# A change to a kernel

A Trainium2 kernel in Tile. Each change is traced through the code before it is run; then its result is given, and at the end why.

## The inputs

From the reference program:

~~~python
D_MODEL = 2048
BATCH = 1
SEQ = 256
DEPTH = 1
A_HEADS = 8
A_HEAD_DIM = 128
A_WIDTH = A_HEADS * A_HEAD_DIM
MOBA_BLOCK = 256
MOBA_TOPK = 3
MOBA_QBLOCK = 64
R_HEADS = 4
R_QK_DIM = 256
R_V_DIM = 512
R_QK_WIDTH = R_HEADS * R_QK_DIM
R_V_WIDTH = R_HEADS * R_V_DIM
R_CHUNK = 256
_FF_RAW = -(-8 * D_MODEL // 3)
D_FF = -(-_FF_RAW // 256) * 256
EPS = 1e-6
SEQ_ALIGN = 256
GLA_HEADS = 4
GLA_DK = 128
GLA_DV = 256
GLA_RANK = 16
GLA_TAU = 16.0
GLA_CHUNK = 64
DIFF_HEADS = 4
DIFF_DQK = 128
DIFF_DV = 2 * DIFF_DQK
Q_BLOCK = 128
D_FF_2 = 5632
CONV_W = 3
GLA_QK = GLA_HEADS * GLA_DK
GLA_V = GLA_HEADS * GLA_DV
DIFF_QK = DIFF_HEADS * 2 * DIFF_DQK
DIFF_V = DIFF_HEADS * DIFF_DV
MIX_WIDTH = GLA_V + DIFF_V
IN_SPLITS = (GLA_QK, GLA_QK, GLA_V, GLA_V, GLA_RANK, DIFF_QK, DIFF_QK, DIFF_V)
IN_COLS = sum(IN_SPLITS)
_drawn_inputs = setup_inputs
def setup_inputs(seed=0):
    out = dict(first_inputs(seed))
    for name, value in second_inputs(seed + 1).items():
        if name != "x":
            out[name + "_2"] = value
    return out
def setup_inputs(seed=0):
    import zlib
    import numpy as np
    out = dict(_drawn_inputs(seed))
    spreads = {}
    factors = {'q_norm': 8.0, 'k_norm': 8.0, 'b_alpha_2': 3.052, 'lambda_q1_2': 8.0, 'conv_b_2': 5.383}
    for name, (base, spread) in spreads.items():
        noise = np.random.default_rng([zlib.crc32(name.encode()), seed]).standard_normal(out[name].shape)
        drawn = base * np.exp(spread * noise) if base else spread * noise
        out[name] = __import__('jax').numpy.asarray(drawn.astype(out[name].dtype))
    for name, factor in factors.items():
        out[name] = (out[name] * factor).astype(out[name].dtype)
    return out
~~~

## The kernel

This version passes the check below. Parts that the changes do not touch are left out, as marked.

~~~python
import math
from collections import deque
from contextlib import ExitStack
import numpy as np
import concourse.bass as bass
import concourse.tile as tile
from concourse import bacc, mybir
from concourse.bass_utils import run_bass_kernel_spmd
F32 = mybir.dt.float32
F32R = mybir.dt.float32r
BF16 = mybir.dt.bfloat16
AF = mybir.ActivationFunctionType
ALU = mybir.AluOpType
AX = mybir.AxisListType
P = 128
S = 256
D = 2048
KT = D // P
EPS = 1e-6
FF = 5632
NG = FF // 512
PARTS = ((0, 6), (6, NG))
A_HEADS = 8
R_HEADS = 4
G_HEADS = 4
D_HEADS = 4
LEVELS = (1, 2, 4, 8, 16, 32, 64)
NEG = -1.0e30
SC128 = 128 ** -0.5
SLOTS = 15
LEAD_DMA = 6
LEAD_SPLIT = 3
RAW_BUFS = 4
PART_BUFS = 4
ACC_BUFS = 4
M_BUFS = 4
class Sched:
    def __init__(self, nc, wpool, blocks, room, roomy):
# ... lines 39 to 41 left out
        self.raw, self.parts = {}, {}
# ... lines 43 to 45 left out
        self.work = (deque(), deque())
        self.pre, self.post = [], []
        self.ended = deque()
    def later(self, n, fn):
        self.timed.append((self.now + n, fn))
    @staticmethod
    def cuts(block, n):
        return [slice(0, n)] if block else [slice(0, n // 2), slice(n // 2, n)]
    def load(self, upto):
        while self.n_dma <= min(upto, len(self.blocks) - 1):
            src = self.blocks[self.n_dma]
            n = src.shape[1]
            raw = self.wp.tile([P, 1024], F32, name="wraw", tag="wraw", bufs=RAW_BUFS)
# ... lines 59 to 64 left out
    def split(self, upto):
        nc = self.nc
        if self.hold is not None:
            upto = min(upto, self.hold)
        while self.n_split <= min(upto, len(self.blocks) - 1):
            self.load(self.n_split)
            n = self.blocks[self.n_split].shape[1]
            raw = self.raw.pop(self.n_split)
            if self.n_split in self.roomy:
                both = self.room([P, 2, 1024], F32R, name="wparts")
                hi, lo = both[:, 0], both[:, 1]
            else:
                hi = self.wp.tile([P, 1024], F32R, name="whi", tag="whi", bufs=PART_BUFS)
                lo = self.wp.tile([P, 1024], F32R, name="wlo", tag="wlo", bufs=PART_BUFS)
            for c in self.cuts(self.n_split, n):
                nc.scalar.activation(hi[:, c], raw[:, c], AF.Copy)
                nc.vector.tensor_tensor(lo[:, c], raw[:, c], hi[:, c].bitcast(F32), op=ALU.subtract)
                if self.n_split == 0:
                    self.between()
            self.parts[self.n_split] = (hi, lo)
            self.n_split += 1
    def advance(self, g):
        where = next(g, None)
        if where == "pre":
            self.pre.append(g)
        elif where == "post":
            self.post.append(g)
    def take(self, n=1):
        pre, self.pre = self.pre, []
# ... lines 94 to 98 left out
        post, self.post = self.post, []
# ... lines 100 to 104 left out
    def end(self, banks, cond, fn, *args):
        self.ended.append((banks, cond, fn, args))
    def drain(self, most=0):
        while self.ended:
            banks, cond, fn, args = self.ended[0]
            if not cond():
                if sum(e[0] for e in self.ended) <= most:
                    return
                if not self.step():
                    assert self.timed
                    self.run_timed()
                continue
            self.ended.popleft()
            g = fn(*args)
            if g is not None:
                self.advance(g)
    def run_timed(self):
        self.now += 1
        due = [f for n, f in self.timed if n <= self.now]
        self.timed = deque((n, f) for n, f in self.timed if n > self.now)
        for f in due:
            f()
    def tick(self):
        self.run_timed()
        self.step()
    def step(self):
        some = False
        for w in self.work:
            while w:
                try:
                    next(w[0])
                    some = True
                    break
                except StopIteration:
                    w.popleft()
        return some
    def flush(self):
        self.drain()
        while self.timed or self.pre or self.post:
            for g in [*self.pre, *self.post]:
                (self.pre if g in self.pre else self.post).remove(g)
                self.advance(g)
            self.run_timed()
def body(ctx, tc, A, out):
    nc = tc.nc
    cst = ctx.enter_context(tc.tile_pool(name="cst", bufs=1))
    big = ctx.enter_context(tc.tile_pool(name="big", bufs=SLOTS))
    wpool = ctx.enter_context(tc.tile_pool(name="wpool", bufs=1))
    tmp = ctx.enter_context(tc.tile_pool(name="tmp", bufs=1))
    ps = ctx.enter_context(tc.tile_pool(name="ps", bufs=1, space=bass.MemoryType.PSUM))
    ctx.enter_context(tc.manual_schedule())
    def slot(shape, dt=F32, name="slot"):
        return big.tile(shape, dt, name=name, tag="T8", bufs=SLOTS)
    def t256(name):
        return tmp.tile([P, S], F32, name=name, tag="u", bufs=6)
    def t384(name):
        return tmp.tile([P, 384], F32, name=name, tag="v", bufs=5)
    def t512(name):
        return tmp.tile([P, 512], F32, name=name, tag="w", bufs=7)
    def small(n, name, bufs=2):
        return tmp.tile([P, n], F32, name=name, tag=name, bufs=bufs)
    def mtile():
        return ps.tile([P, 512], F32, name="m", tag="m", bufs=M_BUFS)
    def acc_tile():
        return ps.tile([P, 512], F32, name="acc", tag="acc", bufs=ACC_BUFS)
    late = []
    def const(name, queue=None):
        src = A[name]
        t = cst.tile(list(src.shape), F32, name="c_" + name, tag="c_" + name)
        if queue is None:
            late.append((t, src))
        else:
            queue.dma_start(t, src)
        return t
    def copy(out, in_, scale=None):
        if scale is None:
            nc.scalar.activation(out, in_, AF.Copy)
        else:
            nc.scalar.activation(out, in_, AF.Identity, scale=scale)
    def tt(out, a, b, op):
        nc.vector.tensor_tensor(out, a, b, op=op)
    def ts(out, a, s, op):
        nc.vector.tensor_scalar(out, a, s, None, op0=op)
    def stt(out, a, s, b, op0, op1):
        nc.vector.scalar_tensor_tensor(out, a, s, b, op0=op0, op1=op1)
    def split(hi, lo, src, scale=None):
        copy(hi, src, scale)
        if scale is None:
            tt(lo, src, hi.bitcast(F32), ALU.subtract)
        else:
            stt(lo, src, scale, hi.bitcast(F32), ALU.mult, ALU.subtract)
    def halves(dst, src, scale=None):
        split(dst[:, 0], dst[:, 1], src, scale)
    def total(out, acc):
        t = tmp.tile([P, S], F32, name="t", tag="t", bufs=2)
        copy(t, acc[:, S:])
        tt(out, acc[:, :S], t, ALU.add)
    def pairs(ap, n=2):
        return ap.rearrange("p (a b) -> p a b", a=n)
    xin = [slot([P, 8, S], name="xin") for _ in range(2)]
    g_mix = const("norm_mix", nc.scalar)
    ident = const("ident")
    relm = const("relm")
    gains = {n: const(n) for n in ("norm_ffn", "attn_pre_norm_2", "ffn_pre_norm_2", "gla_norm_2", "diff_norm_2",
                                   "qk_norm", "lams", "conv_w_2", "conv_b_2")}
    ones = cst.tile([P, P], F32, name="ones")
    nc.vector.memset(ones, 1.0)
    warm = cst.tile([P, 1], F32, name="warm")
    nc.scalar.activation(warm, ones[:, 0:1], AF.Square)
    neghalf = cst.tile([P, 32], F32, name="neghalf")
    nc.vector.memset(neghalf, -0.5)
    junk = cst.tile([P, 512], BF16, name="junk")
    tasks = []
    def yes():
        return True
    def chunks(nk, per):
        return [list(range(k, min(k + per, nk))) for k in range(0, nk, per)]
    def T(arr, f, rhs, evac, when=yes):
        Ts([(arr, f)], rhs, [evac], when)
    def Ts(of, rhs, evacs, when=yes):
        ks = chunks(KT, 8)
        blks = [arr[f, :, c[0] * P:(c[-1] + 1) * P] for c in ks for arr, f in of]
        tasks.append(("T", blks, (ks, rhs, evacs, when)))
    def V(arr, g, lhs, evac, cs=range(KT // 2), when=yes, apart=()):
        blks = [arr[g, c].rearrange("p a b -> p (a b)") for c in cs]
        tasks.append(("V", blks, ([(2 * c, 2 * c + 1) for c in cs], lhs, evac, when, apart)))
    def W(arr, order, lhs, evac, evac_tile, hooks):
        order = list(order)
        blks = [arr[h, n] for h in range(2) for n in range(len(order) // 4)]
        tasks.append(("W", blks, (order, lhs, evac, evac_tile, hooks)))
    def C(fn):
        tasks.append(("C", [], fn))
    st = {}
    class Norm:
        def __init__(self, name, n, dim=D):
            self.name, self.n, self.dim = name, n, dim
            self.ready = False
            self.part = cst.tile([P, 2, n], F32, name="p_" + name)
            self.r = cst.tile([P, 2], F32, name="r_" + name)
        def feed(self, src, k, i, out=None):
            n = src.shape[-1]
            nc.scalar.activation(junk[:, :n] if out is None else out, src, AF.Square,
                                 accum_out=self.part[:, k, i:i + 1])
        def close(self, k=None):
            ms = small(2, "ms")
            if k is None:
                nc.vector.tensor_reduce(ms, self.part, axis=AX.X, op=ALU.add)
                root(self.r, ms, self.dim)
            else:
                nc.vector.tensor_reduce(ms[:, :1], self.part[:, k], axis=AX.X, op=ALU.add)
                root(self.r[:, k:k + 1], ms[:, :1], self.dim)
        def spread(self):
            m = bcast(self.r)
            self.bc = tmp.tile([P, S], F32, name="rbc", tag="rbc", bufs=1)
            copy(self.bc, m[:, :S])
            self.ready = True
    def root(out, ms, dim):
        nc.vector.tensor_scalar(ms, ms, 1.0 / dim, EPS, op0=ALU.mult, op1=ALU.add)
        nc.gpsimd.tensor_tensor(out, ms, neghalf[:, :ms.shape[-1]], op=ALU.pow)
    nx, n1, n2, nm, n3, nf = [Norm(n, c) for n, c in (("x", 1), ("x1", 4), ("x2", 4), ("m", 5), ("x3", 4), ("f", 5))]
    def bcast(col2):
        m = mtile()
        for k in range(2):
            nc.tensor.transpose(m[:, k * P:(k + 1) * P], col2[:, k:k + 1].to_broadcast([P, P]), ident)
        return m
    def new_h(key, n=4):
        st[key] = [None] * n
        st[("due", key)] = deque()
    def h_tile(key, f):
        if st[key][f // 4] is None:
            st[key][f // 4] = slot([P, 4, 2, S], F32R, name=key)
        return st[key][f // 4][:, f % 4]
    def make(key, f):
        due = st[("due", key)]
        while due and due[0][0] <= f:
            due.popleft()[1]()
    def step_of(key, f, fn, wait):
        entry = (f, fn)
        due = st[("due", key)]
        due.append(entry)
        def run():
            while any(e is entry for e in due):
                due.popleft()[1]()
        q.later(wait, run)
    def rhs_of(key, ahead=3):
        def rhs(k):
            make(key, k + ahead)
            return st[key][k // 4][:, k % 4]
        return rhs
    def turn(m, srcs, j, n=2):
        for i in range(n):
            for k, src in enumerate(srcs):
                nc.tensor.transpose(m[:, (i * len(srcs) + k) * P:][:, :P], src[:, (n * j + i) * P:][:, :P], ident)
    def turned(key, f0, srcs, use=None, then=None, gain=None, wait=2):
        def part(j):
            def fn():
                m = mtile()
                turn(m, srcs, j)
                f = f0 + 2 * j
                if use is not None:
                    use(f, m)
                    return
                h_tile(key, f)
                dst = st[key][f // 4][:, f % 4:f % 4 + 2]
                if gain is None:
                    split(dst[:, :, 0], dst[:, :, 1], pairs(m))
                else:
                    for i in range(2):
                        halves(dst[:, i], m[:, i * S:(i + 1) * S], gain(f + i))
            return fn
        for j in range(2):
            step_of(key, f0 + 2 * j, part(j), wait + j)
            if then is not None:
                step_of(key, f0 + 2 * j, lambda f=f0 + 2 * j: then(f), wait + j + 1)
    def cols(g, n=512):
        return slice(g * n, (g + 1) * n)
    hx1 = rhs_of("hx1")
    def alloc(key, shape, n=None, dt=F32):
        def fn():
            st[key] = slot(shape, dt, name=key) if n is None else [slot(shape, dt, name=key) for _ in range(n)]
        C(fn)
    st["qks"] = None
    def qk_evac(key, f, base):
        def evac(acc):
            y = st[key][:, f]
            total(y, acc)
            yield "post"
            sq = tmp.tile([P, S], F32, name="sq", tag="sq", bufs=2)
            nc.scalar.activation(sq, y, AF.Square)
            def stats():
                if st["qks"] is None:
                    st["qks"] = mtile()
                for k in range(2):
                    c = base + 2 * f + k
                    nc.tensor.matmul(st["qks"][:, c:c + 1], sq[:, k * P:(k + 1) * P], ones[:, 0:1],
                                     start=True, stop=True)
            q.later(1, stats)
        return evac
    def raw_evac(key, f):
        return lambda acc: total(st[key][:, f], acc)
    alloc("qa", [P, 8, S])
    alloc("ka", [P, 8, S])
    for f in range(8):
        T(A["w_qa"], f, hx1, qk_evac("qa", f, 0))
    for f in range(8):
        T(A["w_ka"], f, hx1, qk_evac("ka", f, 16))
    def attention():
        yield
        yield
        r = nx.r
        r2 = small(2, "r2")
        tt(r2, r, r, ALU.mult)
        f32t = small(32, "qkf", 1)
        ms = small(32, "qkm", 1)
        tt(pairs(ms, 16), pairs(st["qks"][:, :32], 16), r2[:, None, :].to_broadcast([P, 16, 2]), ALU.mult)
        root(f32t, ms, 128)
        gqk = small(1, "gqk", 1)
        stt(gqk, gains["qk_norm"][:, 0:1], SC128, gains["qk_norm"][:, 1:2], ALU.mult, ALU.mult)
        yield
        yield
        tt(pairs(f32t, 16), pairs(f32t, 16), r[:, None, :].to_broadcast([P, 16, 2]), ALU.mult)
        yield
        st["oa"] = [slot([P, 4, 2, S], F32R, name="oa") for _ in range(2)]
        for h in range(A_HEADS):
            m = bcast(f32t[:, 16 + 2 * h:18 + 2 * h])
            kh = t256("kh")
            stt(kh, st["ka"][:, h], gqk, m[:, :S], ALU.mult, ALU.mult)
            yield
            p, rs = yield from softmax_rows(st["qa"][:, h], kh, f32t[:, 2 * h:2 * h + 2], -(2.0 ** -(h + 1)))
            ts(p[:, :P], p[:, :P], rs[:, 0:1], ALU.mult)
            ts(p[:, P:], p[:, P:], rs[:, 1:2], ALU.mult)
            yield
            pt = transpose_rows(p)
            while ("va", h // 4) not in st:
                yield
            yield
            m = mtile()
            va = st["va"]
            nc.tensor.matmul(m[:, :S], va[:, 0, h * P:(h + 1) * P], pt[:, :S], start=True, stop=False)
            nc.tensor.matmul(m[:, P:S], va[:, 1, h * P:(h + 1) * P], pt[:, S:], start=False, stop=True)
            halves(st["oa"][h // 4][:, h % 4], m[:, :S])
            yield
    def softmax_rows(qT, kT, fq, slope):
        m = mtile()
        nc.tensor.matmul(m[:, :P], qT[:, :P], kT[:, :P], start=True, stop=True)
        nc.tensor.matmul(m[:, P:384], qT[:, P:], kT, start=True, stop=True)
        s = t384("s")
        copy(s[:, :P], m[:, :P], fq[:, 0:1])
        copy(s[:, P:], m[:, P:384], fq[:, 1:2])
        stt(s, relm, slope, s, ALU.mult, ALU.add)
        nmx = small(2, "nmx")
        nc.vector.tensor_reduce(nmx[:, 0:1], s[:, :P], axis=AX.X, op=ALU.max, negate=True)
        nc.vector.tensor_reduce(nmx[:, 1:2], s[:, P:], axis=AX.X, op=ALU.max, negate=True)
        yield
        sums = small(2, "sums", 4)
        nc.scalar.activation(s[:, :P], s[:, :P], AF.Exp, bias=nmx[:, 0:1], accum_out=sums[:, 0:1])
        nc.scalar.activation(s[:, P:], s[:, P:], AF.Exp, bias=nmx[:, 1:2], accum_out=sums[:, 1:2])
        rs = small(2, "rs", 4)
        nc.vector.reciprocal(rs, sums)
        return s, rs
    def transpose_rows(p):
        m = mtile()
        nc.tensor.transpose(m[:, :P], p[:, :P], ident)
        nc.tensor.transpose(m[:, P:S], p[:, P:S], ident)
        nc.tensor.transpose(m[:, S:384], p[:, S:384], ident)
        pt = t384("pt")
        copy(pt, m[:, :384])
        return pt
    C(lambda: q.work[0].append(attention()))
    alloc("va", [P, 2, 1024])
    def v_evac(key, g, norm):
        def evac(accs):
            for k in range(2):
                copy(st[key][:, k, cols(g)], accs[k], norm.r[:, k:k + 1])
            yield "pre"
            yield "pre"
            st[(key, g)] = True
        return evac
    for g in range(2):
        V(A["w_va"], g, hx1, v_evac("va", g, nx))
    alloc("qr", [P, 8, S])
    alloc("kr", [P, 8, S])
    for f in range(8):
        T(A["w_qr"], f, hx1, raw_evac("qr", f))
    for f in range(8):
        T(A["w_kr"], f, hx1, raw_evac("kr", f))
    def vr_evac(g):
        def evac(accs):
            if g % 2 == 0:
                st[f"vr{g // 2}"] = slot([P, 2, 2, 512], name="vr")
            dst = st[f"vr{g // 2}"][:, g % 2]
            for k in range(2):
                sm = small(1, "vsum", 4)
                nc.scalar.activation(dst[:, k], accs[k], AF.Identity, scale=nx.r[:, k:k + 1], accum_out=sm)
                mean = small(1, "vmean", 4)
                ts(mean, sm, 1.0 / 512, ALU.mult)
                ts(dst[:, k], dst[:, k], mean, ALU.subtract)
            yield "pre"
            yield "pre"
            st[("vr", g)] = True
        return evac
    zr = cst.tile([P, R_HEADS, 2], F32, name="zr")
# ... lines 447 to 488 left out
    def gr_evac(g):
        def evac(accs):
            sg = []
            for k in range(2):
                sg.append(t512("sg"))
                nc.scalar.activation(sg[k], accs[k], AF.Silu, scale=nx.r[:, k:k + 1])
            yield "pre"
            for k in range(2):
                stt(sg[k], st["z"][k][:, cols(g)], zr[:, g, k:k + 1], sg[k], ALU.mult, ALU.mult)
            turned("orr", 4 * g, sg, wait=1)
        return evac
# ... lines 500 to 502 left out
    def gate_evac(key, func, n):
        def evac(accs):
            st[key] = [t512("gate") for _ in range(2)]
            for k in range(2):
                nc.scalar.activation(st[key][k], accs[k], func, scale=n.r[:, k:k + 1])
        return evac
    def attn_out(accs):
        for k in range(2):
            tt(st["sa"][k], accs[k], st["sa"][k], ALU.mult)
    def ret_out(g):
        def evac(accs):
            sa, sr = st.pop("sa"), st.pop("sr")
            for k in range(2):
                tt(sr[k], accs[k], sr[k], ALU.mult)
                tt(sr[k], sr[k], sa[k], ALU.add)
            turned("mg", 4 * g, sr)
        return evac
# ... lines 520 to 525 left out
    def load_x1():
        st["x1"] = [slot([P, D], name="x1") for _ in range(2)]
        for k in range(2):
            nc.gpsimd.dma_start(st["x1"][k], A["x_rows"][k])
        new_h("hx2")
    def row_add(key, g, norm, gain):
        def evac(accs):
            xs = [st["x1"][k][:, cols(g)] for k in range(2)]
            for k in range(2):
                tt(xs[k], accs[k], xs[k], ALU.add)
            if norm is None:
                return
            yield "pre"
            for k in range(2):
                norm.feed(xs[k], k, g)
            turned(key, 4 * g, xs, gain=lambda f: gains[gain][:, f:f + 1], wait=1)
            if g == 3:
                q.later(1, norm.close)
        return evac
# ... lines 545 to 547 left out
    def ffn_u(j, n):
        def evac(accs):
            sg = st.pop("gate")
            for k in range(2):
                stt(sg[k], accs[k], n.r[:, k:k + 1], sg[k], ALU.mult, ALU.mult)
            turned("act", 4 * j, sg)
        return evac
    for a, b in PARTS:
        C(lambda n=b - a: new_h("act", n))
        for j in range(a, b):
            V(A["w_f1"], j, rhs_of("hx2"), gate_evac("gate", AF.Silu, n1))
            V(A["w_f1"], NG + j, rhs_of("hx2"), ffn_u(j - a, n1))
        if a:
            C(lambda: new_h("hx3"))
        for g in range(4):
            V(A["w_f1o"], g, lambda k, a=a: rhs_of("act")(k - 4 * a),
              row_add("hx3", g, n2 if a else None, "attn_pre_norm_2"), cs=range(2 * a, 2 * b))
    C(lambda: q.later(2, n2.spread))
    hx3 = rhs_of("hx3")
    def scaled_evac(key, f, n):
        def evac(acc):
            y = st[key][:, f]
            total(y, acc)
            tt(y, y, n.bc, ALU.mult)
        return evac
    def ga_evac(acc):
        g = t256("gaT")
        total(g, acc)
        tt(g, g, n2.bc, ALU.mult)
        nc.vector.memset(g[32:33, :], 1.0)
        st["gaT"] = g
        q.work[0].append(gla_scores())
    def gla_scores():
        lmr = slot([P, 12, P], name="lmr")
        nc.gpsimd.dma_start(lmr, A["lm"])
        mk = slot([P, 12, P], name="mk")
        nc.gpsimd.dma_start(mk[:, :8], A["mk"])
        up = mk[:, 8:].rearrange("p a b -> p (a b)")
        nc.gpsimd.dma_start(up, A["w_alpha_up_2"])
        yield
        lm = slot([P, 12, P], F32R, name="lm")
        copy(lm, lmr)
        la = slot([P, 2, 2, 512], F32R, name="la")
        z = [t512("z") for _ in range(2)]
        e = slot([P, 2, 512], name="e")
        for k in range(2):
            m = mtile()
            nc.tensor.matmul(m, st["gaT"][:, k * P:(k + 1) * P], up, start=True, stop=True)
            copy(z[k], m)
            nc.scalar.activation(e[:, k], m, AF.Abs)
            yield
        nc.scalar.activation(e, e, AF.Exp, scale=-1.0)
        yield
        yield
        nc.scalar.activation(e, e, AF.Ln, bias=ones[:, 0:1])
        yield
        yield
        for k in range(2):
            stt(z[k], z[k], 0.0, e[:, k], ALU.min, ALU.subtract)
            yield
            copy(la[:, 0, k], z[k])
            tt(la[:, 1, k], z[k], la[:, 0, k].bitcast(F32), ALU.subtract)
            yield
        st["sct"] = slot([P, G_HEADS, 384], name="sct")
        while "gqk_done" not in st:
            yield
        for h in range(G_HEADS):
            qT, kT = st["gqk"][:, h], st["gqk"][:, 4 + h]
            hs = slice(h * P, (h + 1) * P)
            E = slot([P, 8, S], name="E")
# ... lines 618 to 627 left out
            for lev in range(len(LEVELS) + 3):
                if lev == 0:
                    cur = (qT, kT)
                elif lev <= len(LEVELS):
                    ql, kl = t256("Ql"), t256("Kl")
                    nc.gpsimd.tensor_tensor(kl, E[:, lev - 1], kT, op=ALU.mult)
                    tt(ql, E[:, lev - 1], qT, ALU.mult)
                    cur = (ql, kl)
                elif lev == len(LEVELS) + 1:
                    ql = t256("Ql")
                    tt(ql[:, :P], E[:, 7, :P], kT[:, :P], ALU.mult)
                    tt(ql[:, P:], E[:, 7, P:], qT[:, P:], ALU.mult)
                    cur = (ql, None)
                if prev is not None:
                    m = mtile()
                    if prev[1] is None:
                        nc.tensor.matmul(m[:, :P], prev[0][:, :P], prev[0][:, P:], start=True, stop=True)
                        nc.scalar.activation(st["sct"][:, h, P:S], m[:, :P], AF.Copy, scale=SC128)
                    else:
                        for k in range(2):
                            ks = slice(k * P, (k + 1) * P)
                            nc.tensor.matmul(m[:, ks], prev[1][:, ks], prev[0][:, ks], start=True, stop=True)
                        mv = pairs(m[:, :S])
                        mask = mk[:, lev - 1][:, None, :].to_broadcast([P, 2, P])
                        dst = pairs(st["sct"][:, h, :], 3)[:, 0:3:2]
                        if lev == 1:
                            tt(dst, mv, mask, ALU.mult)
                        else:
                            x = pairs(t256("Ex"))
                            tt(x, mv, mask, ALU.mult)
                            tt(dst, dst, x, ALU.add)
                prev = cur
                yield
    alloc("gqk", [P, 8, S])
    Ts([(A["w_ga2"], 0), (A["w_gqk"], 0)], hx3, [ga_evac, scaled_evac("gqk", 0, n2)], when=lambda: n2.ready)
    for f in range(1, 8):
        T(A["w_gqk"], f, hx3, scaled_evac("gqk", f, n2))
    def gqk_done():
        st["gqk_done"] = True
    C(gqk_done)
    alloc("dq", [P, 8, S])
    for f in range(8):
        T(A["w_dq"], f, hx3, raw_evac("dq", f))
    alloc("dk", [P, 8, S])
    for f in range(8):
        T(A["w_dk"], f, hx3, scaled_evac("dk", f, n2))
    def diff():
        pr = small(2, "lamp", 1)
        tt(pr, gains["lams"][:, 0:2], gains["lams"][:, 2:4], ALU.mult)
        yield
        m = mtile()
        nc.tensor.matmul(m[:, :2], ones, pr, start=True, stop=True)
        le = small(2, "lame", 1)
        nc.scalar.activation(le, m[:, :2], AF.Exp)
        nlam = small(1, "nlam", 1)
        lam0 = 0.8 - 0.6 * math.exp(0.0)
        stt(nlam, le[:, 1:2], -lam0, le[:, 0:1], ALU.add, ALU.subtract)
        rsc = small(2, "rsc", 1)
        ts(rsc, n2.r, SC128, ALU.mult)
        dg = small(2, "dg", 1)
        ts(dg, gains["diff_norm_2"], 1.0 - lam0, ALU.mult)
        new_h("ob", 2)
        yield
        for h in range(D_HEADS):
            slope = -(2.0 ** (-8.0 * (h + 1) / D_HEADS))
            pp = []
            for c in range(2):
                pp.append((yield from softmax_rows(st["dq"][:, 2 * h + c], st["dk"][:, 2 * h + c], rsc, slope)))
                yield
            (p1, rs1), (p2, rs2) = pp
            ts(rs2, rs2, nlam, ALU.mult)
            for sl, k in ((slice(0, P), 0), (slice(P, 384), 1)):
                ts(p1[:, sl], p1[:, sl], rs1[:, k:k + 1], ALU.mult)
                stt(p1[:, sl], p2[:, sl], rs2[:, k:k + 1], p1[:, sl], ALU.mult, ALU.add)
            yield
            pt = transpose_rows(p1)
            yield
            while ("dv", h // 2) not in st:
                yield
            m = rows_of(pt, st["dv"], h)
            o = t512("o2")
            nc.vector.tensor_copy(o, m)
            rstd = small(2, "rstd")
            yield from row_stats(m, rstd)
            yield
            for k in range(2):
                copy(o[:, cols(k, S)], o[:, cols(k, S)], rstd[:, k:k + 1])
            yield
            m = mtile()
            turn(m, [o[:, :S], o[:, S:]], 0)
            for e in range(2):
                halves(h_tile("ob", 2 * h + e), m[:, cols(e, S)], dg[:, e:e + 1])
            yield
        st["ob_done"] = True
    def rows_of(pt, v, h):
        m = mtile()
        c = slice(h * S, (h + 1) * S)
        nc.tensor.matmul(m[:, :S], pt[:, :P], v[:, 0, c], start=True, stop=True)
        nc.tensor.matmul(m[:, S:], pt[:, P:S], v[:, 0, c], start=True, stop=False)
        nc.tensor.matmul(m[:, S:], pt[:, S:], v[:, 1, c], start=False, stop=True)
        return m
    def row_stats(m, out):
        ss = small(2, "ss")
        for k in range(2):
            nc.scalar.activation(junk[:, :S], m[:, cols(k, S)], AF.Square, accum_out=ss[:, k:k + 1])
        yield
        root(out, ss, 256)
    def gla_out():
        st["og"] = slot([P, 2, 1024], name="og")
        hr = small(2, "hr", 1)
        ts(hr, n2.r, 0.5, ALU.mult)
        st["hr"] = hr
        for h in range(G_HEADS):
            while ("gv", h // 2) not in st:
                yield
            m = rows_of(st["sct"][:, h], st["gv"], h)
            nc.vector.tensor_copy(st["og"][:, :, cols(h, S)], pairs(m))
            yield from row_stats(m, zr[:, h])
            yield
            tt(zr[:, h], zr[:, h], hr, ALU.mult)
            st[("og", h)] = True
            yield
    C(lambda: q.work[1].append(diff()))
    alloc("dv", [P, 2, 1024])
    for g in range(2):
        V(A["w_dv"], g, hx3, v_evac("dv", g, n2))
    alloc("gv", [P, 2, 1024])
    C(lambda: q.work[0].append(gla_out()))
    for g in range(2):
        V(A["w_gv"], g, hx3, v_evac("gv", g, n2))
    def gg_evac(g):
        def evac(accs):
            th = [t512("th") for _ in range(2)]
            for k in range(2):
                nc.scalar.activation(th[k], accs[k], AF.Tanh, scale=st["hr"][:, k:k + 1])
            yield "pre"
            for k in range(2):
                stt(th[k], th[k], 1.0, accs[k], ALU.add, ALU.mult)
                for i in range(2):
                    h = 2 * g + i
                    stt(th[k][:, cols(i, S)], th[k][:, cols(i, S)], zr[:, h, k:k + 1], st["og"][:, k, cols(h, S)],
                        ALU.mult, ALU.mult)
            turned("og_hl", 4 * g, th, gain=lambda f: gains["gla_norm_2"][:, f % 2:f % 2 + 1], wait=1)
        return evac
    C(lambda: new_h("og_hl", 2))
    for g in range(2):
        V(A["w_gg"], g, hx3, gg_evac(g), when=lambda g=g: ("og", 2 * g + 1) in st)
    def all_mixed():
        q.drain()
        while "ob_done" not in st:
            assert q.step()
        st["mm"] = [slot([P, D], name="mm") for _ in range(2)]
        st["post"] = slot([P, D], name="post")
        nc.gpsimd.dma_start(st["post"], A["attn_post_norm_2"])
        new_h("hx4")
    C(all_mixed)
    og_hl = rhs_of("og_hl")
    def mixed(k):
        return og_hl(k) if k < 8 else st["ob"][k // 4 - 2][:, k % 4]
    def mix_part(acc, k, i, c):
        nm.feed(acc, k, i)
        tt(st["mm"][k][:, c], acc, st["post"][:, c], ALU.mult)
    def wo2_evac(g):
        def evac(accs):
            for k in range(2):
                mix_part(accs[k], k, g, cols(g))
        return evac
    MIX = [*range(8, 16), *range(8)]
    for g in range(3):
        V(A["w_o_2"], g, mixed, wo2_evac(g), cs=[4, 5, 6, 7, 0, 1, 2, 3])
    def wo2_last(accs):
        for k in range(2):
            mix_part(accs[k][:, :S], k, 3, cols(6, S))
    def wo2_tile(k):
        def evac(acc):
            mix_part(acc[:, :S], k, 4, cols(7, S))
            nm.close(k)
        return evac
    def x4_row(k, g):
        x, y = [st[n][k][:, cols(g)] for n in ("x1", "mm")]
        stt(x, y, nm.r[:, k:k + 1], x, ALU.mult, ALU.add)
        n3.feed(x, k, g)
    def x4_turn(k, g):
        m = mtile()
        turn(m, [st["x1"][k][:, cols(g)]], 0, 4)
        for i in range(4):
            f = 4 * g + i
            halves(h_tile("hx4", f)[:, :, cols(k, P)], m[:, cols(i, P)], gains["ffn_pre_norm_2"][:, f:f + 1])
    def hooks(*fns):
        return [[(lambda f=f, a=a: f(*a)) for f, *a in row] for row in fns]
    W(A["w_o_2s"], MIX, mixed, wo2_last, wo2_tile, hooks(
        [(x4_row, 0, 0)], [(x4_row, 0, 1), (x4_turn, 0, 0)], [(x4_row, 0, 2), (x4_turn, 0, 1)],
        [(x4_row, 0, 3), (x4_turn, 0, 2)]))
    after = hooks([(x4_turn, 0, 3), (x4_row, 1, 0)], [(x4_row, 1, 1), (x4_turn, 1, 0)],
                  [(x4_row, 1, 2), (x4_turn, 1, 1)], [(x4_row, 1, 3), (x4_turn, 1, 2)],
                  [(x4_turn, 1, 3), (n3.close,)])
    cw, cb = gains["conv_w_2"], gains["conv_b_2"]
    def scaled(name, accs, n):
        y = [t512(name) for _ in range(2)]
        for k in range(2):
            copy(y[k], accs[k], n.r[:, k:k + 1])
        return y
    def conv(f0):
        def use(f, m):
            c = t512("cv")
            st[("cv", f)] = c
            f += f0
            for i in range(2):
                y, x = c[:, cols(i, S)], m[:, cols(i, S)]
                nc.scalar.activation(y, x, AF.Identity, scale=cw[:, 2, f + i:f + i + 1], bias=cb[:, f + i:f + i + 1])
                stt(y[:, 1:], x[:, :S - 1], cw[:, 1, f + i:f + i + 1], y[:, 1:], ALU.mult, ALU.add)
                stt(y[:, 2:], x[:, :S - 2], cw[:, 0, f + i:f + i + 1], y[:, 2:], ALU.mult, ALU.add)
        return use
    def gelu(f):
        c = st[("cv", f)]
        nc.scalar.activation(c, c, AF.Gelu_apprx_tanh)
    def gated(f, m):
        make("conv", f)
        c = st[("cv", f)]
        tt(c, m, c, ALU.mult)
    def act_split(f):
        h_tile("act", f)
        dst = st["act"][f // 4][:, f % 4:f % 4 + 2]
        split(dst[:, :, 0], dst[:, :, 1], pairs(st.pop(("cv", f))))
    def f2_evac(key, j, use, then):
        def evac(accs):
            turned(key, 4 * j, scaled("ab", accs, n3), use, then)
        return evac
    def f_out(g, part):
        def evac(accs):
            for k in range(2):
                y = st["ff"][k][:, cols(g)]
                if part == 0:
                    copy(y, accs[k])
                else:
                    out_sum(accs[k], k, g, cols(g))
            if part:
                yield "pre"
                for k in range(2):
                    out_gain(k, cols(g))
        return evac
    def out_sum(acc, k, i, c):
        y = st["ff"][k][:, c]
        tt(y, acc, y, ALU.add)
        nf.feed(y, k, i)
    def out_gain(k, c):
        y = st["ff"][k][:, c]
        tt(y, y, st["post"][:, c], ALU.mult)
    def f_last(accs):
        for k in range(2):
            out_sum(accs[k][:, :S], k, 3, cols(6, S))
        for k in range(2):
            out_gain(k, cols(6, S))
    def out_row(k, g):
        x, y = [st[n][k][:, cols(g)] for n in ("x1", "ff")]
        stt(y, y, nf.r[:, k:k + 1], x, ALU.mult, ALU.add)
        nc.sync.dma_start(out[k][:, cols(g)], y)
    def f_tile(k):
        def evac(acc):
            out_sum(acc[:, :S], k, 4, cols(7, S))
            nf.close(k)
            out_gain(k, cols(7, S))
            if k:
                for g in range(4):
                    out_row(k, g)
        return evac
    hx4 = lambda k: st["hx4"][k // 4][:, k % 4]
    def act_row(k):
        return st["act"][k // 4][:, k % 4]
    def start_ff():
        st["ff"] = [slot([P, D], name="ff") for _ in range(2)]
        st["post"] = slot([P, D], name="post")
        nc.gpsimd.dma_start(st["post"], A["ffn_post_norm_2"])
    for a, b in PARTS:
        C(lambda n=b - a: (new_h("act", n), new_h("conv", 0)))
# ... lines 903 to 917 left out
    def load_xin(n=1):
        for f in [next(loads) for _ in range(n)]:
            nc.sync.dma_start(xin[f // 8][:, f % 8:f % 8 + 2], A["x"][:, f:f + 2])
    def split_x(n):
        for f in [next(hxs) for _ in range(n)]:
            halves(h_tile("hx1", f), xin[f // 8][:, f % 8], g_mix[:, f:f + 1])
# ... lines 924 to 928 left out
    q.load(LEAD_DMA - 1)
    for i, (t, src) in enumerate(late):
        q.later(i + 2, lambda t=t, src=src: nc.sync.dma_start(t, src))
    q.between = lambda: split_x(4)
    q.split(0)
    split_x(2)
    q.split(1)
    split_x(6)
    def x_stats():
        xr = [slot([P, D], name="xr") for _ in range(2)]
        for k in range(2):
            nc.gpsimd.dma_start(xr[k], A["x_rows"][k])
            yield
        for k in range(2):
            yield
            yield
            nx.feed(xr[k], k, 0, out=xr[k])
        yield
        nx.close()
    q.work[0].append(x_stats())
    def row_products(accs, parts, ks, lhs, toks, n, first, last):
        hi, lo = parts
        for k in toks:
            for i, kk in enumerate(ks):
                x = lhs(kk)[:, :, k * P:(k + 1) * P]
                w = slice(i * n, (i + 1) * n)
                b, e = first and i == 0, last and i == len(ks) - 1
                nc.tensor.matmul(accs[k], x[:, 0], hi[:, w], start=b, stop=False)
                nc.tensor.matmul(accs[k], x[:, 1], hi[:, w], start=False, stop=False)
                nc.tensor.matmul(accs[k], x[:, 0], lo[:, w], start=False, stop=e)
    def by_tiles(ks, accs, lhs, n, first, last, hook, between=None):
        kept = []
        q.hold = q.pos + len(ks) - 1
        for t in range(2):
            for i, kk in enumerate(ks):
                if t == 0:
                    kept += q.take()
                row_products(accs, kept[i], kk, lhs, [t], n, first and i == 0, last and i == len(ks) - 1)
                if t:
                    q.hold += 1
# ... lines 969 to 977 left out
    for kind, blks, what in tasks:
# ... lines 979 to 1016 left out
        else:
# ... lines 1018 to 1027 left out
            ends = [evac_tile(k) for k in range(2)]
            by_tiles(quads, [r[:, :S] for r in rows], src, S, True, True,
                     lambda t, i: hook[i] if t else (), lambda t: ends[t](rows[t]))
    q.flush()
    assert not any(q.work) and not q.timed and not q.pre and not q.post
def _consts():
    i = np.arange(S)
    rel = i[:, None] - i[None, :]
    relm = np.where(rel >= 0, rel, -NEG).astype(np.float32)
    relm = np.concatenate([relm[:P, :P], relm[P:]], axis=1)
    decay = np.zeros((P, R_HEADS, 384), np.float32)
    for h in range(R_HEADS):
        lg = math.log(1.0 - 2.0 ** (-5.0 - h))
        d = np.where(rel >= 0, np.exp(lg * np.maximum(rel, 0)), 0.0) * 256 ** -0.5
        decay[:, h, :S] = d.T[:P]
        decay[:, h, S:] = d.T[P:, P:]
    t = np.arange(P)
    lm = np.zeros((P, 12, P), np.float32)
    mk = np.zeros((P, 8, P), np.float32)
    mk[:, 0] = np.eye(P) * SC128
    for n, L in enumerate(LEVELS):
        blk = t // L
        odd = blk % 2 == 1
        start, end = blk * L, blk * L + L - 1
        for c in range(P):
            if odd[c]:
                lm[start[c]:c + 1, n, c] = 1.0 / 16
            else:
                lm[c + 1:end[c] + 1, n, c] = 1.0 / 16
        mk[:, n + 1] = ((blk[None, :] == blk[:, None] + 1) & odd[None, :]) * SC128
    lm[:, 7] = (t[:, None] > t[None, :]) / 16.0
    lm[:, 8:11] = lm[:, 4:7]
    lm[:, 11] = (t[:, None] <= t[None, :]) / 16.0
    return {"ident": np.eye(P, dtype=np.float32), "relm": relm, "decay": decay, "lm": lm, "mk": mk}
def _tblk(w):
    k, f = w.shape
    return np.ascontiguousarray(w.reshape(k // P, P, f // P, P).transpose(2, 1, 0, 3).reshape(f // P, P, k))
def _vblk(w):
    k, f = w.shape
    return np.ascontiguousarray(w.reshape(k // (2 * P), 2, P, f // 512, 512).transpose(3, 0, 2, 1, 4))
def _wblk(w, order):
    k = w.shape[0] // P
    w = w[:, -512:].reshape(k, P, 2, 256)[list(order)]
    return np.ascontiguousarray(w.reshape(len(order) // 4, 4, P, 2, 256).transpose(3, 0, 2, 1, 4).reshape(2, -1, P, 1024))
def _cols(g):
    return np.ascontiguousarray(g.reshape(-1, P).T)
def _layout(a):
    r = _consts()
    r["x_rows"] = np.ascontiguousarray(a["x"][0].reshape(2, P, D))
    r["x"] = np.ascontiguousarray(a["x"][0].T.reshape(KT, P, S).transpose(1, 0, 2))
    w = a["w_in"][0]
# ... lines 1079 to 1095 left out
    up = np.zeros((P, 512), np.float32)
    up[:16] = a["w_alpha_up_2"][0]
    up[32] = a["b_alpha_2"][0]
# ... lines 1099 to 1112 left out
def kernel(**inputs):
    arrays = _layout({n: np.asarray(v) for n, v in inputs.items()})
    nc = bacc.Bacc("TRN2", target_bir_lowering=False, num_devices=1)
    aps = {n: nc.dram_tensor("in_" + n, v.shape, F32, kind="ExternalInput").ap() for n, v in arrays.items()}
    out = nc.dram_tensor("out", (2, P, D), F32, kind="ExternalOutput").ap()
    with tile.TileContext(nc) as tc, ExitStack() as ctx:
        body(ctx, tc, aps, out)
    r = run_bass_kernel_spmd(nc, [{"in_" + n: v for n, v in arrays.items()}], core_ids=[0])
    got = r.results[0]["out"]
    return np.ascontiguousarray(got.reshape(1, S, D))
~~~

## The check

Each version is built for the chip and then run in the instruction-level simulator with its race detector on. The run must end, and the outputs must be finite and agree with the reference within bounds. A version can fail by a data race, a semaphore race, a deadlock, NaN or inf, wrong values, a read of memory that it has not written, or a refusal by the build. The simulator fills memory that was never written with NaN and refuses most reads of bytes that still belong to an earlier tile. Tile gives a tile its slot at its first write; tiles of one tag take their slots in the order in which the code first writes them, while other ready work may be reordered; a deadlock over slots is found when the kernel is built. The race detector takes semaphore waits and drains, with what follows from them, as order. Queue order serves between TensorE's matmuls and transposes, except in the row-tile case below; on another engine it does not order a compute instruction's write after an earlier compute instruction's read, whatever the distance. It also counts as data races, when nothing orders them, two engines on one PSUM bank and 32-partition quadrant, reads included; two matmuls from different row tiles of one tiling mode into one bank and quadrant; and two Pool instructions in which different Q7 cores both read or both write the same 16 partitions, the cores being counted from each operand's start partition. A wait on an engine's compute instruction covers its earlier compute instructions. Most reads of SBUF or PSUM bytes last written under another tensor's name are refused, padding included.

## Change 1, to the kernel above

~~~diff
--- before.py
+++ after.py
@@ -160,7 +160,7 @@
     def t384(name):
         return tmp.tile([P, 384], F32, name=name, tag="v", bufs=5)
     def t512(name):
-        return tmp.tile([P, 512], F32, name=name, tag="w", bufs=7)
+        return tmp.tile([P, 512], F32, name=name, tag="w", bufs=6)
     def small(n, name, bufs=2):
         return tmp.tile([P, n], F32, name=name, tag=name, bufs=bufs)
     def mtile():
@@ -195,6 +195,11 @@
             stt(lo, src, scale, hi.bitcast(F32), ALU.mult, ALU.subtract)
     def halves(dst, src, scale=None):
         split(dst[:, 0], dst[:, 1], src, scale)
+    def highs_lows(parts):
+        for dst, src, scale in parts:
+            copy(dst[:, 0], src, scale)
+        for dst, src, scale in parts:
+            stt(dst[:, 1], src, scale, dst[:, 0].bitcast(F32), ALU.mult, ALU.subtract)
     def total(out, acc):
         t = tmp.tile([P, S], F32, name="t", tag="t", bufs=2)
         copy(t, acc[:, S:])
@@ -309,8 +314,7 @@
                 if gain is None:
                     split(dst[:, :, 0], dst[:, :, 1], pairs(m))
                 else:
-                    for i in range(2):
-                        halves(dst[:, i], m[:, i * S:(i + 1) * S], gain(f + i))
+                    highs_lows([(dst[:, i], m[:, cols(i, S)], gain(f + i)) for i in range(2)])
             return fn
         for j in range(2):
             step_of(key, f0 + 2 * j, part(j), wait + j)
@@ -342,6 +346,17 @@
         return evac
     def raw_evac(key, f):
         return lambda acc: total(st[key][:, f], acc)
+    def v_evac(key, g, norm):
+        def evac(accs):
+            for k in range(2):
+                copy(st[key][:, k, cols(g)], accs[k], norm.r[:, k:k + 1])
+            yield "pre"
+            yield "pre"
+            st[(key, g)] = True
+        return evac
+    alloc("va", [P, 2, 1024])
+    for g in range(2):
+        V(A["w_va"], g, hx1, v_evac("va", g, nx), when=lambda: nx.ready)
     alloc("qa", [P, 8, S])
     alloc("ka", [P, 8, S])
     for f in range(8):
@@ -411,17 +426,6 @@
         copy(pt, m[:, :384])
         return pt
     C(lambda: q.work[0].append(attention()))
-    alloc("va", [P, 2, 1024])
-    def v_evac(key, g, norm):
-        def evac(accs):
-            for k in range(2):
-                copy(st[key][:, k, cols(g)], accs[k], norm.r[:, k:k + 1])
-            yield "pre"
-            yield "pre"
-            st[(key, g)] = True
-        return evac
-    for g in range(2):
-        V(A["w_va"], g, hx1, v_evac("va", g, nx))
     alloc("qr", [P, 8, S])
     alloc("kr", [P, 8, S])
     for f in range(8):
@@ -562,7 +566,7 @@
         for g in range(4):
             V(A["w_f1o"], g, lambda k, a=a: rhs_of("act")(k - 4 * a),
               row_add("hx3", g, n2 if a else None, "attn_pre_norm_2"), cs=range(2 * a, 2 * b))
-    C(lambda: q.later(2, n2.spread))
+    C(lambda: q.later(4, n2.spread))
     hx3 = rhs_of("hx3")
     def scaled_evac(key, f, n):
         def evac(acc):
@@ -577,19 +581,21 @@
         nc.vector.memset(g[32:33, :], 1.0)
         st["gaT"] = g
         q.work[0].append(gla_scores())
+    mk = cst.tile([P, 8, P], BF16, name="mk")
     def gla_scores():
-        lmr = slot([P, 12, P], name="lmr")
-        nc.gpsimd.dma_start(lmr, A["lm"])
-        mk = slot([P, 12, P], name="mk")
-        nc.gpsimd.dma_start(mk[:, :8], A["mk"])
-        up = mk[:, 8:].rearrange("p a b -> p (a b)")
+        lmr = slot([P, 16, P], name="lmr")
+        nc.gpsimd.dma_start(lmr[:, :12], A["lm"])
+        up = lmr[:, 12:].rearrange("p a b -> p (a b)")
         nc.gpsimd.dma_start(up, A["w_alpha_up_2"])
+        eb = slot([P, 2, 8, P], name="e")
+        nc.gpsimd.dma_start(eb[:, 1], A["mk"])
+        e = pairs(eb[:, 0].rearrange("p a b -> p (a b)"))
         yield
         lm = slot([P, 12, P], F32R, name="lm")
-        copy(lm, lmr)
+        copy(lm, lmr[:, :12])
+        copy(mk, eb[:, 1])
         la = slot([P, 2, 2, 512], F32R, name="la")
         z = [t512("z") for _ in range(2)]
-        e = slot([P, 2, 512], name="e")
         for k in range(2):
             m = mtile()
             nc.tensor.matmul(m, st["gaT"][:, k * P:(k + 1) * P], up, start=True, stop=True)
@@ -642,7 +648,7 @@
                     m = mtile()
                     if prev[1] is None:
                         nc.tensor.matmul(m[:, :P], prev[0][:, :P], prev[0][:, P:], start=True, stop=True)
-                        nc.scalar.activation(st["sct"][:, h, P:S], m[:, :P], AF.Copy, scale=SC128)
+                        copy(st["sct"][:, h, P:S], m[:, :P])
                     else:
                         for k in range(2):
                             ks = slice(k * P, (k + 1) * P)
@@ -658,19 +664,16 @@
                             tt(dst, dst, x, ALU.add)
                 prev = cur
                 yield
+    alloc("dv", [P, 2, 1024])
+    for g in range(2):
+        V(A["w_dv"], g, hx3, v_evac("dv", g, n2))
+    T(A["w_ga2"], 0, hx3, ga_evac)
     alloc("gqk", [P, 8, S])
-    Ts([(A["w_ga2"], 0), (A["w_gqk"], 0)], hx3, [ga_evac, scaled_evac("gqk", 0, n2)], when=lambda: n2.ready)
-    for f in range(1, 8):
+    for f in range(8):
         T(A["w_gqk"], f, hx3, scaled_evac("gqk", f, n2))
     def gqk_done():
         st["gqk_done"] = True
     C(gqk_done)
-    alloc("dq", [P, 8, S])
-    for f in range(8):
-        T(A["w_dq"], f, hx3, raw_evac("dq", f))
-    alloc("dk", [P, 8, S])
-    for f in range(8):
-        T(A["w_dk"], f, hx3, scaled_evac("dk", f, n2))
     def diff():
         pr = small(2, "lamp", 1)
         tt(pr, gains["lams"][:, 0:2], gains["lams"][:, 2:4], ALU.mult)
@@ -690,9 +693,11 @@
         yield
         for h in range(D_HEADS):
             slope = -(2.0 ** (-8.0 * (h + 1) / D_HEADS))
+            while ("dqk", h) not in st:
+                yield
             pp = []
             for c in range(2):
-                pp.append((yield from softmax_rows(st["dq"][:, 2 * h + c], st["dk"][:, 2 * h + c], rsc, slope)))
+                pp.append((yield from softmax_rows(*[st["dqk"][h // 2][:, 4 * (h % 2) + i + c] for i in (0, 2)], rsc, slope)))
                 yield
             (p1, rs1), (p2, rs2) = pp
             ts(rs2, rs2, nlam, ALU.mult)
@@ -715,8 +720,7 @@
             yield
             m = mtile()
             turn(m, [o[:, :S], o[:, S:]], 0)
-            for e in range(2):
-                halves(h_tile("ob", 2 * h + e), m[:, cols(e, S)], dg[:, e:e + 1])
+            highs_lows([(h_tile("ob", 2 * h + e), m[:, cols(e, S)], dg[:, e:e + 1]) for e in range(2)])
             yield
         st["ob_done"] = True
     def rows_of(pt, v, h):
@@ -726,35 +730,49 @@
         nc.tensor.matmul(m[:, S:], pt[:, P:S], v[:, 0, c], start=True, stop=False)
         nc.tensor.matmul(m[:, S:], pt[:, S:], v[:, 1, c], start=False, stop=True)
         return m
-    def row_stats(m, out):
+    def row_stats(m, out, scale=1.0):
         ss = small(2, "ss")
         for k in range(2):
             nc.scalar.activation(junk[:, :S], m[:, cols(k, S)], AF.Square, accum_out=ss[:, k:k + 1])
         yield
-        root(out, ss, 256)
+        root(out, ss, 256 / scale)
     def gla_out():
         st["og"] = slot([P, 2, 1024], name="og")
         hr = small(2, "hr", 1)
         ts(hr, n2.r, 0.5, ALU.mult)
         st["hr"] = hr
+        hs = small(2, "hs", 1)
+        ts(hs, hr, SC128, ALU.mult)
         for h in range(G_HEADS):
             while ("gv", h // 2) not in st:
                 yield
             m = rows_of(st["sct"][:, h], st["gv"], h)
             nc.vector.tensor_copy(st["og"][:, :, cols(h, S)], pairs(m))
-            yield from row_stats(m, zr[:, h])
-            yield
-            tt(zr[:, h], zr[:, h], hr, ALU.mult)
+            yield from row_stats(m, zr[:, h], SC128 * SC128)
+            yield
+            tt(zr[:, h], zr[:, h], hs, ALU.mult)
             st[("og", h)] = True
             yield
+    def dqk_evac(h, i):
+        def evac(acc):
+            if h % 2 == 0 and i == 0:
+                st.setdefault("dqk", []).append(slot([P, 8, S], name="dqk"))
+            y = st["dqk"][h // 2][:, 4 * (h % 2) + i]
+            total(y, acc)
+            if i >= 2:
+                tt(y, y, n2.bc, ALU.mult)
+            if i == 3:
+                yield "post"
+                st[("dqk", h)] = True
+        return evac
     C(lambda: q.work[1].append(diff()))
-    alloc("dv", [P, 2, 1024])
-    for g in range(2):
-        V(A["w_dv"], g, hx3, v_evac("dv", g, n2))
+    for h in range(D_HEADS):
+        for i in range(4):
+            T(A["w_dk" if i >= 2 else "w_dq"], 2 * h + i % 2, hx3, dqk_evac(h, i))
     alloc("gv", [P, 2, 1024])
-    C(lambda: q.work[0].append(gla_out()))
     for g in range(2):
         V(A["w_gv"], g, hx3, v_evac("gv", g, n2))
+    C(lambda: q.work[0].append(gla_out()))
     def gg_evac(g):
         def evac(accs):
             th = [t512("th") for _ in range(2)]
@@ -775,7 +793,7 @@
     def all_mixed():
         q.drain()
         while "ob_done" not in st:
-            assert q.step()
+            assert q.step() or "ob_done" in st
         st["mm"] = [slot([P, D], name="mm") for _ in range(2)]
         st["post"] = slot([P, D], name="post")
         nc.gpsimd.dma_start(st["post"], A["attn_post_norm_2"])
@@ -810,9 +828,8 @@
     def x4_turn(k, g):
         m = mtile()
         turn(m, [st["x1"][k][:, cols(g)]], 0, 4)
-        for i in range(4):
-            f = 4 * g + i
-            halves(h_tile("hx4", f)[:, :, cols(k, P)], m[:, cols(i, P)], gains["ffn_pre_norm_2"][:, f:f + 1])
+        highs_lows([(h_tile("hx4", f)[:, :, cols(k, P)], m[:, cols(f - 4 * g, P)],
+                     gains["ffn_pre_norm_2"][:, f:f + 1]) for f in range(4 * g, 4 * g + 4)])
     def hooks(*fns):
         return [[(lambda f=f, a=a: f(*a)) for f, *a in row] for row in fns]
     W(A["w_o_2s"], MIX, mixed, wo2_last, wo2_tile, hooks(
@@ -833,8 +850,10 @@
             st[("cv", f)] = c
             f += f0
             for i in range(2):
+                nc.scalar.activation(c[:, cols(i, S)], m[:, cols(i, S)], AF.Identity,
+                                     scale=cw[:, 2, f + i:f + i + 1], bias=cb[:, f + i:f + i + 1])
+            for i in range(2):
                 y, x = c[:, cols(i, S)], m[:, cols(i, S)]
-                nc.scalar.activation(y, x, AF.Identity, scale=cw[:, 2, f + i:f + i + 1], bias=cb[:, f + i:f + i + 1])
                 stt(y[:, 1:], x[:, :S - 1], cw[:, 1, f + i:f + i + 1], y[:, 1:], ALU.mult, ALU.add)
                 stt(y[:, 2:], x[:, :S - 2], cw[:, 0, f + i:f + i + 1], y[:, 2:], ALU.mult, ALU.add)
         return use
@@ -945,6 +964,7 @@
             nx.feed(xr[k], k, 0, out=xr[k])
         yield
         nx.close()
+        nx.ready = True
     q.work[0].append(x_stats())
     def row_products(accs, parts, ks, lhs, toks, n, first, last):
         hi, lo = parts
@@ -1044,7 +1064,7 @@
     t = np.arange(P)
     lm = np.zeros((P, 12, P), np.float32)
     mk = np.zeros((P, 8, P), np.float32)
-    mk[:, 0] = np.eye(P) * SC128
+    mk[:, 0] = np.eye(P)
     for n, L in enumerate(LEVELS):
         blk = t // L
         odd = blk % 2 == 1
@@ -1054,7 +1074,7 @@
                 lm[start[c]:c + 1, n, c] = 1.0 / 16
             else:
                 lm[c + 1:end[c] + 1, n, c] = 1.0 / 16
-        mk[:, n + 1] = ((blk[None, :] == blk[:, None] + 1) & odd[None, :]) * SC128
+        mk[:, n + 1] = ((blk[None, :] == blk[:, None] + 1) & odd[None, :])
     lm[:, 7] = (t[:, None] > t[None, :]) / 16.0
     lm[:, 8:11] = lm[:, 4:7]
     lm[:, 11] = (t[:, None] <= t[None, :]) / 16.0
~~~

### Trace

1. Hunks in order.
 - Tag "w" goes from 7 to 6 buffers.
 - `highs_lows` writes all highs, then all lows; it is used in `turned`, `diff` and `x4_turn`.
 - The `va` products move before `qa`, with `when=lambda: nx.ready`.
 - `n2.spread` is delayed from 2 to 4 ticks.
 - `mk` becomes a BF16 constant; `up` moves into `lmr[:, 12:]`, and `e` with the raw mask into one slot, `eb`.
 - SC128 leaves the masks and the `sct` copy and enters `row_stats` and `hs`.
 - `dv` comes before `w_ga2`, which runs alone and without `when`.
 - `dq`/`dk` become two `dqk` slots with flags.
 - `gla_out` is appended after the `gv` tasks.
 - The assert in `all_mixed` is widened.
 - The convolution runs both activations first.
 - `nx.ready = True` is set after `nx.close()`.

2. Tag "w", 2 KiB each, now 6. In the gate phase `sa` takes 2 and `sr` 2, with an earlier `sr` pair whose turns are due 2 to 3 ticks later: at most 6. In `gg_evac`, if both evacuations run in one drain, `th` takes 4, and `diff` holds one `o2` at a time, since `halves`/`highs_lows` of one head precede the next `rows_of`: 5. In the convolution, two `cv` and two `ab` for one j, with the next pair after eight more blocks: 4 to 6. Whether retention uses this tag stands in lines left out. No circular wait is seen.

3. `highs_lows`: does a low read its high before it is written? Trip i=0 copies `dst[:, 0]` for f, i=1 for f+1, then `stt(dst[:, 1], src, scale, dst[:, 0].bitcast(F32), ...)` follows for each. In `x4_turn`, `cols(f - 4 * g, P)` gives 0:128, 128:256, up to 384:512, as before. Each `stt` has one PSUM input and one SBUF input, which the Trainium skill allows on its PSUM page. `cols` is defined later in `body` but is called only when tasks run. ACT and DVE read one bank; their tiles are tracked, so the two are serialised.

4. `va` first. Is `nx.r` read before it is written? The evacuation reads `norm.r[:, k:k + 1]` only once `cond()` is true. `x_stats` takes eight `next` calls: two DMAs (1, 2), pauses (3, 4), feed 0 (5), pause (6), feed 1 (7), then close and `nx.ready = True` at the eighth, which ends in StopIteration. There `step()` may return False, and `drain` asserts `self.timed`. The late constants number at least eleven and are queued at i + 2, the last due at tick 12 or later; x_stats ends by about tick 8, so `timed` is not empty. The following `cond()` is true. One task has eight blocks, so the flag is up at about its end in any case.

5. `hx1` readiness for `va`: block 0 has two cuts, so `between` runs `split_x(4)` twice, then 2 and 6: all 16 tiles are emitted before the tasks. V and T blocks are both 1024 wide, so `wraw` is unaffected. Which block numbers are roomy is in lines left out.

6. `attention` now follows `ka` directly and is followed by T tasks. Could it read `st["qks"][:, :32]` before the last statistics? ka 7's evacuation has condition `yes`, yields "post", and queues `stats` one tick later. `attention` pauses twice and reads in its third `next`. Both advance once per tick, and `tick` runs `run_timed` before `step`: stats come before the read. The code after it changes from V to T, but the pace is per tick, and neither kind makes `drain` step, because their conditions hold. The body of `take` is left out, so the exact margin is not shown; the pace is unchanged. `("va", h // 4)` is set long before.

7. `n2.r` for `dv`, and `n2.bc` without `when`. `row_add` for g=3 feeds at its "pre" and queues `norm.close` one tick on; the spread at 4 comes after it. The `dv` evacuation comes after eight blocks. `ga_evac` comes after sixteen more, so `n2.bc` exists. `hx3` for the first V block is k = 0, 1, with `make(key, k + 3)`; k = 12 comes at the seventh block, after the g=3 turn was queued.

8. `gla_scores`. `lmr` is [P,16,P] F32 = 8 KiB, one slot; `up` is [P,512], written by DMA before the matmul. `eb` is [P,2,8,P] = 8 KiB; `e` is [P,2,512], and both k are written by Abs before Exp. `copy(mk, eb[:, 1])` casts to BF16 in SBUF; 0 and 1 are exact. Mask indices run from `lev - 1` = 0 (lev 1) to 7 (lev 8), all inside [P,8,P]; lev 9 takes the `prev[1] is None` arm. The multiply has PSUM fp32 and SBUF bf16 inputs; the output is fp32 in SBUF. All legal.

9. Values. Every part of `sct` now lacks SC128: the masks, and `copy(st["sct"][:, h, P:S], m[:, :P])`. So `og` is larger by 1/SC128. `root(out, ss, 256 / scale)` multiplies by SC128²/256 and adds the same EPS, giving the old r. Then `zr` times `hs` = hr·SC128, multiplied by `og`, restores the old product. The root of `diff` keeps scale 1.0. It closes exactly.

10. `dqk`. For h=0 and h=2 at i=0 a slot is appended; `y` is index `4 * (h % 2) + i`. Head 1, c=1 reads 4+0+1 = 5 (w_dq block 3) and 4+2+1 = 7 (w_dk block 3, scaled by `n2.bc`). Correct. The flag is set after i=3, and FIFO evacuation has emitted i=0..2. `diff` yields while it is absent; the gv and gg tasks still bring the takes that advance "post", so no loop without progress.

11. Slots, 15. Midway through `dqk`: x1 2, hx3 4, dv, gqk, lm, la, sct, E make 12; dqk 2 gives 14; the first `ob` 15. The first `dqk` is done after head 1's scores, and `lm`/`la` once head 3's E is formed, before `gv` and the second `ob` are written. The old slot of `mk` is gone. Early on, `lmr`, `eb`, `lm`, `la` with x1, hx3, dv, gqk make 12. Yields in lines 618 to 627 are unseen, so the pacing is approximate.

12. SBUF space, printed tiles in bytes: slots 122880, weights 49152, u 6144, v 7680, w 12288, t, sq and rbc 5120, constants about 7392, small tags about 1344. Sum about 212000, against about 208 KiB (212992) that the Trainium skill's SBUF page gives as usable. The change adds 2048 for `mk` and 32 for `hs` and removes 2048: growth of 32 bytes. Retention's small tags are unseen, so the remaining margin cannot be formed, but 32 bytes is small.

13. `gla_out` order: it queues behind `gla_scores` in `work[0]`, so `sct` is complete; `("og", h)` is set before its yield, so `drain` sees it without an empty step. `("gv", 1)` arrives within the first gg task. In `all_mixed`, the end of `diff` may make `step()` False with `ob_done` set, and the widened assert covers that. The convolution's `stt` lines touch only their own i's half, after its activation.

14. Weighing: no certain fault. The riskiest new access is the `va` evacuation's read of `nx.r`, closed by `when=lambda: nx.ready` set after `nx.close()`. Residual risk lies in slot pacing (tags "w" and T8), a build deadlock, and the narrow SBUF margin. The forecast is that the version passes.

Verdict before the run: it passes the check (chance of passing: 80 in 100).

### Result

The version passed the check.

## Why change 1 passed

A near version deadlocked:

~~~text
DeadlockException: Deadlock detected!
Tile ob_13186 (needed by I-13187, InstActivation from kernel.py::183) is waiting for a slot of tag 'T8' of pool 'big' (bufs=15); all of that tag's slots are held by E_12987, dqk_12590, dqk_13167, dv_11735, gqk_12118, hx3_11147, hx3_11352, hx3_11557, hx3_11763, la_12144, lm_12142, mk_12115, sct_12409, x1_5914, x1_5915.
Tile wraw_13234 (needed by I-13235, InstDMACopy from kernel.py::60) is waiting for a slot of tag 'wraw' (without tag= or offset=, a tile's tag is its name) of pool 'wpool' (bufs=4); all of that tag's slots are held by wraw_13074, wraw_13111, wraw_13145, wraw_13192.
[cut]
~~~

From that version to this one (the hunks that bear on the fault; 6 others are left out):

~~~diff
--- before.py
+++ after.py
@@ -161,5 +161,5 @@
         return tmp.tile([P, 384], F32, name=name, tag="v", bufs=5)
     def t512(name):
-        return tmp.tile([P, 512], F32, name=name, tag="w", bufs=7)
+        return tmp.tile([P, 512], F32, name=name, tag="w", bufs=6)
     def small(n, name, bufs=2):
         return tmp.tile([P, n], F32, name=name, tag=name, bufs=bufs)
@@ -582,17 +582,19 @@
         st["gaT"] = g
         q.work[0].append(gla_scores())
+    mk = cst.tile([P, 8, P], BF16, name="mk")
     def gla_scores():
-        lmr = slot([P, 12, P], name="lmr")
-        nc.gpsimd.dma_start(lmr, A["lm"])
-        mk = slot([P, 12, P], name="mk")
-        nc.gpsimd.dma_start(mk[:, :8], A["mk"])
-        up = mk[:, 8:].rearrange("p a b -> p (a b)")
+        lmr = slot([P, 16, P], name="lmr")
+        nc.gpsimd.dma_start(lmr[:, :12], A["lm"])
+        up = lmr[:, 12:].rearrange("p a b -> p (a b)")
         nc.gpsimd.dma_start(up, A["w_alpha_up_2"])
+        eb = slot([P, 2, 8, P], name="e")
+        nc.gpsimd.dma_start(eb[:, 1], A["mk"])
+        e = pairs(eb[:, 0].rearrange("p a b -> p (a b)"))
         yield
         lm = slot([P, 12, P], F32R, name="lm")
-        copy(lm, lmr)
+        copy(lm, lmr[:, :12])
+        copy(mk, eb[:, 1])
         la = slot([P, 2, 2, 512], F32R, name="la")
         z = [t512("z") for _ in range(2)]
-        e = slot([P, 2, 512], name="e")
         for k in range(2):
             m = mtile()
~~~

The weakest place is tag `T8`, with 15 slots, where `diff` and `gla_scores` overlap. When `diff` first writes `ob`, the printed code can still hold two `x1`, four `hx3`, `dv`, `gqk`, `lm`, `la`, `sct`, one `E` and two `dqk`: 14 slots. `ob` takes the fifteenth.

In the near version `mk = slot([P, 12, P], name="mk")` was read by the mask products up to the last head. The message lists exactly those 14 tiles and `mk_12115`, so `ob_13186` had no slot. Its first writer, I-13187, is an `InstActivation`. Likely the ScalarE work behind it, such as the weight high parts and the `sct` copies, stopped too, so neither `E` nor a `wraw` could be released; the printed part of the message does not name those instructions.

Now `mk = cst.tile([P, 8, P], BF16, name="mk")` lies outside the pool, the raw mask shares the short-lived slot `eb`, and `up` shares `lmr`. Its 2048 bytes per partition are matched by `bufs=6` on tag "w", also 2048 less.

The kernel before the change kept `mk` in a slot as well. There `diff` was queued only after every `dq` and `dk` product, so its `ob` came much later against `gla_scores`.

The deciding rule, a fixed slot count taken at the first write, comes from the stated check and the message.

On a chip. No chip run of this version is shown, and a pass in the simulator leaves that open.

The trace in hindsight. Step 11 decided it: its 12, then 14, then 15 match the message's holders without `mk`, and it noted that the old slot of `mk` is gone.

Two steps are partly false. Step 2: "Whether retention uses this tag stands in lines left out"; the printed `gr_evac` takes `t512("sg")` twice per call. The rest of retention is left out. Step 7: `ga_evac` comes ten blocks after the first `dv` evacuation, not "sixteen more": eight of the second `dv` task and two of `w_ga2`; its conclusion stands.

Step 14 named the read of `nx.r` as riskiest; the near run points to `T8`.

Steps 5, 6, 11 and 12 leaned on left-out lines, step 11 also on a guess that slots free before `gv` and the second `ob`. The pass settles the doubts about slot pacing, tag "w" at 6 and SBUF space for this build.

To carry over. When a change makes two generators overlap that draw on one slot tag, list every tile still to be read at the later one's first write and compare with `bufs`; a small table read to the end, such as `mk` here, costs a whole slot.
